# A change to a kernel

A Trainium2 kernel in Tile for eight cores. Each change is traced through the code before it is run; then its result is given, and at the end why.

## The inputs

From the reference program:

~~~python
D_MODEL = 1024
BATCH = 1
SEQ = 512
DEPTH = 1
SB_HEADS = 8
SB_HEAD_DIM = 64
SB_WIDTH = SB_HEADS * SB_HEAD_DIM
Q_BLOCK = 128
RW_HEADS = 8
RW_HEAD_DIM = 64
RW_WIDTH = RW_HEADS * RW_HEAD_DIM
DECAY_LORA = 64
ICLR_LORA = 64
GATE_LORA = 128
GN_EPS = 64e-5
D_FF = 4 * D_MODEL
PLE_DIM = 256
NORM_EPS = 1e-6
SB_COLS = 3 * SB_WIDTH
RW_COLS = 3 * RW_WIDTH + DECAY_LORA + ICLR_LORA + GATE_LORA
GATE_COLS = 2 * D_MODEL
IN_COLS = SB_COLS + RW_COLS + GATE_COLS
kernel_name = "hybrid_stickbreak_rwkv7_gated_block"
_drawn_inputs = setup_float32
def setup_float32(seed: int = 0) -> dict:
    key = jax.random.key(0)
    ks = jax.random.split(key, 26)
    nrm = lambda k, shape, fan_in: jax.random.normal(k, shape, jnp.float32) * (fan_in ** -0.5)
    gain = lambda k, shape: 1.0 + 0.02 * jax.random.normal(k, shape, jnp.float32)
    L = DEPTH
    return {
        "x": jax.random.normal(ks[0], (BATCH, SEQ, D_MODEL), jnp.float32),
        "p": jax.random.normal(ks[1], (DEPTH, BATCH, SEQ, PLE_DIM), jnp.float32),
        "attn_norm_g": gain(ks[2], (L, D_MODEL)),
        "w_in": nrm(ks[3], (L, D_MODEL, IN_COLS), D_MODEL),
        "shift_mu": jax.random.uniform(ks[4], (L, RW_COLS), jnp.float32, 0.0, 1.0),
        "decay_w0": jax.random.uniform(ks[5], (L, RW_WIDTH), jnp.float32, -3.0, 1.0),
        "decay_w2": 0.5 * nrm(ks[6], (L, DECAY_LORA, RW_WIDTH), DECAY_LORA),
        "iclr_a0": 0.1 * jax.random.normal(ks[7], (L, RW_WIDTH), jnp.float32),
        "iclr_a2": 0.5 * nrm(ks[8], (L, ICLR_LORA, RW_WIDTH), ICLR_LORA),
        "gate_g2": nrm(ks[9], (L, GATE_LORA, RW_WIDTH), GATE_LORA),
        "k_k": 0.85 + 0.02 * jax.random.normal(ks[10], (L, RW_WIDTH), jnp.float32),
        "k_a": gain(ks[11], (L, RW_WIDTH)),
        "r_k": 0.1 * jax.random.normal(ks[12], (L, RW_HEADS, RW_HEAD_DIM), jnp.float32),
        "ln_x_w": gain(ks[13], (L, RW_WIDTH)),
        "ln_x_b": 0.01 * jax.random.normal(ks[14], (L, RW_WIDTH), jnp.float32),
        "w_up_sb": nrm(ks[15], (L, SB_WIDTH, D_MODEL), SB_WIDTH),
        "w_up_rw": nrm(ks[16], (L, RW_WIDTH, D_MODEL), RW_WIDTH),
        "w_out": nrm(ks[17], (L, D_MODEL, D_MODEL), D_MODEL),
        "mlp_norm_g": gain(ks[18], (L, D_MODEL)),
        "w_ff1": nrm(ks[19], (L, D_MODEL, D_FF), D_MODEL),
        "w_ff2": nrm(ks[20], (L, D_FF, D_MODEL), D_FF),
        "ple_norm_g": gain(ks[21], (L, D_MODEL)),
        "w_ple_gate": nrm(ks[22], (L, D_MODEL, D_MODEL), D_MODEL),
        "w_ple_proj": nrm(ks[23], (L, PLE_DIM, D_MODEL), PLE_DIM),
        "final_norm_g": gain(ks[24], (D_MODEL,)),
    }
def setup_float32(seed=0):
    import zlib
    import numpy as np
    out = dict(_drawn_inputs(seed))
    spreads = {}
    factors = {'attn_norm_g': 4.111,
     'decay_w2': 4.08,
     'iclr_a0': 4.384,
     'k_k': 200.0,
     'k_a': 8.0,
     'ln_x_w': 200.0,
     'ln_x_b': 200.0,
     'mlp_norm_g': 23.814,
     'ple_norm_g': 200.0,
     'final_norm_g': 23.02,
     'p': 16.207,
     'w_ple_gate': 34.358,
     'w_ple_proj': 16.116}
    for name, (base, spread) in spreads.items():
        noise = np.random.default_rng([zlib.crc32(name.encode()), seed]).standard_normal(out[name].shape)
        drawn = base * np.exp(spread * noise) if base else spread * noise
        out[name] = __import__('jax').numpy.asarray(drawn.astype(out[name].dtype))
    for name, factor in factors.items():
        out[name] = (out[name] * factor).astype(out[name].dtype)
    return out
def setup_inputs():
    return {k: jnp.asarray(v).astype(jnp.bfloat16) for k, v in setup_float32(0).items()}
~~~

## The kernel

This version passes the check below. Parts that the changes do not touch are left out, as marked.

~~~python
import math
from contextlib import ExitStack
import numpy as np
import concourse.bass as bass
from concourse import mybir
ALU = mybir.AluOpType
ACT = mybir.ActivationFunctionType
BF = mybir.dt.bfloat16
F16 = mybir.dt.float16
F32 = mybir.dt.float32
F32R = mybir.dt.float32r
ALL = [list(range(8))]
CORES = ("core_a", "core_b", "hbm")
DC = math.exp(-0.5)
# ... lines 15 to 30 left out
def _tables():
# ... lines 32 to 35 left out
    cols["ident"] = (r == c).astype(np.float32)
    cols["up_strict"] = ((r < c) & same).astype(np.float32)
    cols["up_incl"] = ((r <= c) & same).astype(np.float32)
    cols["lo_strict"] = ((r > c) & same).astype(np.float32)
    cols["negtri"] = -(r >= c).astype(np.float32)
    cols["causal"] = (r < c).astype(np.float32)
    cols["negmask"] = -60000.0 * (r >= c).astype(np.float32)
    cols["bdones"] = same.astype(np.float32)
    cols["center"] = (r == c).astype(np.float32) - same / 64.0
    cols["mean"] = same / 64.0
    cols["lo1"] = (((r // 2) == (c // 2)) & (r > c)).astype(np.float32)
    for s in (1, 2, 4, 8, 16, 32):
        cols["up%d" % s] = (((r // (2 * s)) == (c // (2 * s))) & ((r // s) < (c // s))).astype(np.float32)
    cols["id64"] = 64.0 * (r == c)
    names = list(cols)
    return names, np.concatenate([cols[n] for n in names], axis=1).astype(np.float16)
def kernel(tc, ins, outs):
    nc = tc.nc
    out = outs[0]
    V, S, G, T = nc.vector, nc.scalar, nc.gpsimd, nc.tensor
    pid = nc.sync.partition_id()
    def mm(o, l, r, start=True, stop=True, **kw):
        return T.matmul(o, lhsT=l, rhs=r, start=start, stop=stop, **kw)
    with (
        tc.sbuf_pool(name="c", bufs=1) as cp,
        tc.sbuf_pool(name="w", bufs=1) as wp,
# ... lines 62 to 68 stand in the diff
        def bank(shape, nm):
            return ps.tile(shape, F32, name=nm, tag="bank")
        def abank(shape, nm):
            return pa_.tile(shape, F32, name=nm, tag="abank")
        NAT = "natural_log_exp_and_others"
        SIG = "sigmoid_and_others"
        S.preload_act_table_set(NAT)
        gains = cp.tile([128, 4, 8], BF, name="gains")
        mul_ = cp.tile([128, 2], BF, name="mul_")
        vec = cp.tile([64, 16], BF, name="vec")
        mu = ins["shift_mu"][0]
        ident = cp.tile([128, 128], F16, name="ident")
        G.memset(ident[:], 1.0)
        G.affine_select(out=ident[:], in_=ident[:], pattern=[[1, 128]], compare_op=ALU.is_equal,
                        fill=0.0, base=0, channel_multiplier=-1)
        xt = [dp.tile([128, 1024], BF, name=f"xt{i}", tag=f"xt{i}") for i in range(4)]
        for i in range(4):
            nc.sync.dma_start(out=xt[i][:], in_=ins["x"][0, 128 * i:128 * i + 128, :])
        S.dma_start(out=gains[:, 0, :], in_=ins["attn_norm_g"][0].rearrange("(p k) -> p k", k=8))
        S.dma_start(out=mul_[:], in_=mu[1536:1792].rearrange("(a p) -> p a", p=128))
        for j, o in enumerate((512, 0, 1024)):
            nc.sync.dma_start(out=vec[:, j:j + 1], in_=mu[bass.ds(pid * 64 + o, 64)].unsqueeze(1))
        w2a2 = cp.tile([128, 64], BF, name="w2a2")
        S.dma_start(out=w2a2[0:64, :], in_=ins["decay_w2"][0])
        S.dma_start(out=w2a2[64:128, :], in_=ins["iclr_a2"][0])
        for col, nm in ((3, "decay_w0"), (4, "iclr_a0"), (5, "k_k"), (6, "k_a")):
            G.dma_start(out=vec[:, col:col + 1], in_=ins[nm][0].unsqueeze(1))
        G.dma_start(out=vec[:, 8:9], in_=ins["r_k"][0, 0].unsqueeze(1))
        g2 = cp.tile([128, 64], BF, name="g2")
        G.dma_start(out=g2[:], in_=ins["gate_g2"][0])
        G.dma_start(out=vec[:, 9:10], in_=ins["ln_x_w"][0].unsqueeze(1))
        G.dma_start(out=vec[:, 10:11], in_=ins["ln_x_b"][0].unsqueeze(1))
        win = ins["w_in"][0].rearrange("(p kt) c -> p kt c", kt=8)
        wl = dp.tile([128, 8, 256], BF, name="wl")
        wk = dp.tile([128, 8, 64], BF, name="wk", tag="wk")
        wr = dp.tile([128, 8, 64], BF, name="wr", tag="wr")
        wv = dp.tile([128, 8, 64], BF, name="wv", tag="wv")
        wqk = dp.tile([128, 8, 128], BF, name="wqk")
        wav = dp.tile([128, 8, 64], BF, name="wav")
        wg = dp.tile([128, 8, 2, 128], BF, name="wg")
        nc.sync.dma_start(out=wl[:], in_=win[:, :, 3072:3328])
        nc.sync.dma_start(out=wk[:], in_=win[:, :, bass.ds(pid * 64 + 2048, 64)])
        nc.sync.dma_start(out=wr[:], in_=win[:, :, bass.ds(pid * 64 + 1536, 64)])
        nc.sync.dma_start(out=wv[:], in_=win[:, :, bass.ds(pid * 64 + 2560, 64)])
        names, tab = _tables()
        tab_d = nc.inline_tensor(tab, "consts_tab")
        tb = cp.tile([128, tab.shape[1]], F16, name="tb")
        nc.sync.dma_start(out=tb[:], in_=tab_d[:])
        M = {n: tb[:, 128 * i:128 * i + 128] for i, n in enumerate(names)}
        nc.sync.dma_start(out=wqk[:, :, 0:64], in_=win[:, :, bass.ds(pid * 64, 64)])
        nc.sync.dma_start(out=wqk[:, :, 64:128], in_=win[:, :, bass.ds(pid * 64 + 512, 64)])
        nc.sync.dma_start(out=wav[:], in_=win[:, :, bass.ds(pid * 64 + 1024, 64)])
        nc.sync.dma_start(out=wg[:, :, 0, :], in_=win[:, :, bass.ds(pid * 128 + 3328, 128)])
        nc.sync.dma_start(out=wg[:, :, 1, :], in_=win[:, :, bass.ds(pid * 128 + 4352, 128)])
        xo = lp.tile([64, 1024], BF, name="xo")
        nc.sync.dma_start(out=xo[:], in_=ins["x"][0, bass.ds(pid * 64, 64), :])
        po = lp.tile([64, 256], BF, name="po")
        nc.sync.dma_start(out=po[:], in_=ins["p"][0, 0])
        def wload(nm, src_ap, kt):
            t = wp.tile([128, kt, 1024 if kt != 8 or nm != "w_ff1" else 512], BF, name="t_" + nm)
            r = src_ap.rearrange("(kt p) c -> p kt c", p=128)
            for k in range(0, kt, 2):
# ... lines 131 to 133 left out
        for n, nm in enumerate(("mlp_norm_g", "ple_norm_g")):
            nc.sync.dma_start(out=gains[:, n + 1, :], in_=ins[nm][0].rearrange("(k p) -> p k", p=128))
        nc.sync.dma_start(out=gains[:, 3, :], in_=ins["final_norm_g"][:].rearrange("(k p) -> p k", p=128))
# ... lines 137 to 140 left out
        wpp = wload("w_ple_proj", ins["w_ple_proj"][0], 2)
        wpg = wload("w_ple_gate", ins["w_ple_gate"][0], 8)
        ones = cp.tile([128, 128], BF, name="ones")
        G.memset(ones[:], 1.0)
        nones = cp.tile([128, 128], F16, name="nones")
        G.memset(nones[:], -1.0)
        zeros = cp.tile([128, 128], F16, name="zeros")
        G.memset(zeros[:], 0.0)
        hT = [dp.tile([128, 8, 258], F16, name=f"hT{h}") for h in range(2)]
        G.memset(hT[0][:, :, 0:2], 0.0)
        epsb = cp.tile([128, 8], F32, name="epsb")
        for j, val in enumerate((64e-5 / 256, 1e-6, -math.log(8.0), 10.0 * math.log(2.0))):
            G.memset(epsb[:, j:j + 1], val)
        scm = cp.tile([128, 256], F32, name="scm")
        G.memset(scm[:], 1.0)
        G.memset(scm[:].rearrange("p (c t) -> p c t", t=64)[:, :, 0:1], 0.0)
        e1 = dp.tile([128, 4, 65], F32, name="e1")
        G.memset(e1[:, :, 0:1], 1.0)
# ... lines 159 to 282 stand in the diff
        V.scalar_tensor_tensor(bneg[:], kkn[:], -1.0, ic[:], op0=ALU.mult, op1=ALU.mult)
# ... lines 284 to 445 stand in the diff
                for j in range(4):
                    mm(ptm[:, g, j, :], src[hs, j, 128 * g:128 * g + 128], ident[hs, hs])
# ... lines 448 to 465 stand in the diff
            mm(pP[hs, g % 2], tt[:, g, 1, :], kbm[:, g, 1])
        dw = dp.tile([128, 4, 64], F32, name="dw")
        for h in range(2):
            hs = slice(64 * h, 64 * h + 64)
            G.tensor_tensor(dw[hs], ident[hs, hs].unsqueeze(1).broadcast_to([64, 4, 64]),
                            e1[hs, :, 64:65].broadcast_to([64, 4, 64]), op=ALU.mult)
        Pc = dp.tile([128, 4, 64], F16, name="Pc")
        V.tensor_tensor(Pc[:], pP[:].rearrange("p a b c -> p (a b) c"), dw[:], op=ALU.add)
        pQ = bank([128, 4, 64], "pQ")
        mm(pQ[:].rearrange("p a b -> p (a b)"), zeros[:], src[:, 0, :], skip_group_check=True)
        for c in range(7):
            n = c + 1
            hn = slice(64 * (n // 4), 64 * (n // 4) + 64)
            g, e = c // 2, c % 2
            mm(pQ[hn, n % 4, :], kbm[:, g, 0, e, :], rh[:, g, 2, :], start=False, skip_group_check=True)
            mm(pQ[hn, n % 4, :], kbm[:, g, 1, e, :], tt[:, g, 0, :], start=False, skip_group_check=True)
        pG = bank([128, 2, 128], "pG")
        for g in range(4):
            hs = slice(64 * (g // 2), 64 * (g // 2) + 64)
            mm(pG[hs, g % 2], tt[:, g, 1, :], ab[:, g, 1, :])
        Gc = dp.tile([128, 256], F16, name="Gc")
        V.tensor_tensor(Gc[:], pG[:].rearrange("p a b -> p (a b)"), ar[:, 1, :].bitcast(F32), op=ALU.add)
        pY = bank([128, 256], "pY")
        mm(pY[:], zeros[:], src[:, 0, :], skip_group_check=True)
        st = dp.tile([128, 4, 64], F16, name="st")
        for c in range(7):
            hc = slice(64 * (c // 4), 64 * (c // 4) + 64)
            n = c + 1
            hn = slice(64 * (n // 4), 64 * (n // 4) + 64)
            if c > 0:
                mm(pQ[hn, n % 4, :], Pc[hc, c % 4, :], st[hc, c % 4, :], start=False, skip_group_check=True)
            V.tensor_copy(st[hn, n % 4, :], pQ[hn, n % 4, :])
            ts = slice(64 * (n % 4), 64 * (n % 4) + 64)
            mm(pY[hn, ts], st[hn, n % 4, :], Gc[hn, ts], start=False, skip_group_check=True)
            if c < 4:
                g = c
                hs = slice(64 * (g // 2), 64 * (g // 2) + 64)
# ... lines 503 to 508 stand in the diff
        gg = dp.tile([128, 256], F32, name="gg", tag="wr")
        S.copy(gg[:], pg[:])
        pvb = bank([128, 4], "pvb")
        mm(pvb[:, 0:3], idup[:].rearrange("p a b -> p (a b)"), vec[:, 8:11])
# ... lines 513 to 530 stand in the diff
            o = lp.tile([128, 4, 64], F16, name=nm)
            r2 = recv[:].rearrange("p (k e) f -> p k e f", e=2)
            V.tensor_copy(o[0:64], r2[:, :, 0, :])
            S.copy(o[64:128], r2[:, :, 1, :])
            pu = bank([128, 8, 64], nm + "p")
            for ct in range(8):
                for kt in range(4):
                    mm(pu[:, ct, :], wt[:, kt, 128 * ct:128 * ct + 128], o[:, kt, :], start=kt == 0, stop=kt == 3)
            return pu
        ys = dp.tile([128, 256], F16, name="ys")
        V.tensor_copy(ys[:], pY[:])
        pc = bank([128, 256], "pc")
        mm(pc[:], M["center"], ys[:])
        sq = dp.tile([128, 256], BF, name="sq")
        S.square(sq[:], pc[:])
        pvv = bank([128, 256], "pvv")
        mm(pvv[:], M["mean"], sq[:])
        lv = dp.tile([128, 256], F32, name="lv", tag="kk2")
        S.activation(lv[:], pvv[:], ACT.Ln, bias=epsb[:, 0:1])
        rv = dp.tile([128, 256], F32, name="rv", tag="n2")
        S.activation(rv[:], lv[:], ACT.Exp, scale=-0.5)
        rg = dp.tile([128, 256], F32, name="rg", tag="rn")
        V.tensor_tensor(rg[:], rv[:], wgn[:], op=ALU.mult)
        o1 = dp.tile([128, 256], F32, name="o1", tag="sw")
        V.tensor_tensor(o1[:], pc[:], rg[:], op=ALU.mult)
        ow = dp.tile([64, 8, 64], F16, name="ow", tag="kkn")
        for h in range(2):
            hs = slice(64 * h, 64 * h + 64)
            V.tensor_tensor(ow[:, 4 * h:4 * h + 4, :], c4(o1[hs, :]), c4(bvg[hs, :]), op=ALU.add)
        owr = lp.tile([64, 8, 64], F16, name="owr")
        a2a(owr[:], ow[:], "R p S f -> S p R f")
        S.preload_act_table_set(SIG)
        gs = lp.tile([128, 2, 8, 64], F16, name="gs", tag="yr1")
        S.activation(gs[:], gr[:], ACT.Sigmoid)
        S.preload_act_table_set(NAT)
        pus = up(oar, wus, "osT")
        msb = lp.tile([128, 8, 64], F32, name="msb")
# ... lines 568 to 570 left out
        dp = tok.enter_context(tc.sbuf_pool(name="e", bufs=1, reuse_waits="tile"))
# ... lines 572 to 575 left out
        V.tensor_tensor(mg[:], mrw[:], msb[:], op=ALU.add)
        def proj(wt, rhs, nm):
            o = bank([128, 8, 64], nm)
            for ct in range(8):
                for kt in range(8):
                    mm(o[:, ct, :], wt[:, kt, 128 * ct:128 * ct + 128], rhs[:, kt, :], start=kt == 0, stop=kt == 7)
# ... lines 582 to 584 left out
        V.tensor_tensor(x1[:], px1[:], xoT[:], op=ALU.add)
        def norm(x, gi, nm, bias):
            sq = dp.tile([128, 8, 64], BF, name=nm + "q")
            S.square(sq[:], x[:])
            xg_ = dp.tile([128, 8, 64], F32, name=nm + "g")
            V.tensor_tensor(xg_[:], x[:], gf[:, gi, :].unsqueeze(2).broadcast_to([128, 8, 64]), op=ALU.mult)
            pss = bank([128, 64], nm + "p")
            for kt in range(8):
                mm(pss[:], ones[:], sq[:, kt, :], start=kt == 0, stop=kt == 7)
            l = dp.tile([128, 64], F32, name=nm + "l")
            S.activation(l[:], pss[:], ACT.Ln, scale=1.0 / 1024, bias=epsb[:, 1:2])
            r = dp.tile([128, 64], F32, name=nm + "r")
            if bias is None:
                S.activation(r[:], l[:], ACT.Exp, scale=-0.5)
            else:
                S.activation(r[:], l[:], ACT.Exp, scale=-0.5, bias=bias)
            h = dp.tile([128, 8, 64], F16, name=nm + "h")
            V.tensor_tensor(h[:], xg_[:], r[:].unsqueeze(1).broadcast_to([128, 8, 64]), op=ALU.mult)
            return h
        h2 = norm(x1, 1, "n2", epsb[:, 2:3])
        ha = lp.tile([128, 8, 8, 64], F16, name="ha", tag="big")
# ... lines 606 to 616 left out
        with tc.collective(replica_groups=ALL, shared_outs=[t[:] for t in yr], sems=4) as cc:
            def arrive(q):
                cc.wait_inc(cc.sems[q], inc, acquire=[yr[q][:]])
            for q in range(4):
                yq = dp.tile([128, 2, 512], F16, name=f"yq{q}")
                for c in range(2):
                    ct = 2 * q + c
# ... lines 624 to 630 left out
                inc = cc.remote_dma_broadcast_einops(yr[q][:], yq[:].rearrange("p c (s f) -> p c s f", s=8),
                                                     remote_sem=cc.sems[q], rearrange="R p c S f -> S p R c f")
# ... lines 633 to 657 left out
        for kt in range(8):
# ... lines 659 to 664 left out
        for a in range(2):
# ... lines 666 to 668 left out
            hs = slice(64 * a, 64 * a + 64)
# ... lines 670 to 679 left out
~~~

## The check

Each version is built for the chip and then run in the instruction-level simulator with its race detector on. The run must end, and the outputs must be finite and agree with the reference within bounds. A version can fail by a data race, a semaphore race, a deadlock, NaN or inf, wrong values, a read of memory that it has not written, or a refusal by the build. The simulator fills memory that was never written with NaN and refuses most reads of bytes that still belong to an earlier tile. Tile gives a tile its slot at its first write; tiles of one tag take their slots in the order in which the code first writes them, while other ready work may be reordered; a deadlock over slots is found when the kernel is built. The race detector takes semaphore waits and drains, with what follows from them, as order. Queue order serves between TensorE's matmuls and transposes, except in the row-tile case below; on another engine it does not order a compute instruction's write after an earlier compute instruction's read, whatever the distance. It also counts as data races, when nothing orders them, two engines on one PSUM bank and 32-partition quadrant, reads included; two matmuls from different row tiles of one tiling mode into one bank and quadrant; and two Pool instructions in which different Q7 cores both read or both write the same 16 partitions, the cores being counted from each operand's start partition. A wait on an engine's compute instruction covers its earlier compute instructions. Most reads of SBUF or PSUM bytes last written under another tensor's name are refused, padding included.

## Change 1, to the kernel above

~~~diff
--- before.py
+++ after.py
@@ -62,7 +62,7 @@
         tc.sbuf_pool(name="l", bufs=1) as lp,
         tc.psum_pool(name="ps", bufs=5) as ps,
         tc.psum_pool(name="pa", bufs=3) as pa_,
-        tc.manual_schedule(engines={mybir.EngineType.Activation}),
+        tc.manual_schedule(engines={mybir.EngineType.Activation, mybir.EngineType.DVE, mybir.EngineType.PE}),
     ):
         head = ExitStack()
         dp = head.enter_context(tc.sbuf_pool(name="d", bufs=1))
@@ -159,124 +159,154 @@
         kbm = dp.tile([128, 4, 2, 2, 64], F16, name="kbm")
         G.memset(kbm[:], 0.0)
         gf = cp.tile([128, 4, 8], F32, name="gf")
-        V.tensor_copy(gf[:, 0, :], gains[:, 0, :])
         muf = cp.tile([128, 2], F32, name="muf")
-        V.tensor_copy(muf[:], mul_[:])
         omu = cp.tile([128, 2], F32, name="omu")
-        V.tensor_scalar(omu[:], mul_[:], -1.0, 1.0, op0=ALU.mult, op1=ALU.add)
         idup = cp.tile([64, 2, 64], F16, name="idup")
-        V.tensor_copy(idup[:], ident[0:64, 0:64].unsqueeze(1).broadcast_to([64, 2, 64]))
         idr = cp.tile([128, 128], F32R, name="idr")
-        V.tensor_copy(idr[:], ident[:])
+        bdr = cp.tile([128, 128], F32R, name="bdr")
         ss = dp.tile([128, 4], F32, name="ss")
         rs = dp.tile([128, 4], F32, name="rs")
-        for i in range(4):
-            junk = dp.tile([128, 1024], BF, name="junk", tag="junk", bufs=1)
-            if i % 2 == 0:
-                S.activation(junk[:], xt[i][:], ACT.Square, accum_out=ss[:, i:i + 1])
-            else:
-                junk2 = dp.tile([128, 1024], BF, name="junk2", tag="junk2", bufs=1)
-                V.scalar_tensor_tensor(junk2[:], xt[i][:], 1.0, xt[i][:], op0=ALU.mult, op1=ALU.mult,
-                                       accum_out=ss[:, i:i + 1])
-            if i % 2 == 0:
-                continue
-            q = slice(i - 1, i + 1)
+        junk = [dp.tile([128, 1024], BF, name=f"junk{n}", tag=f"junk{n}") for n in range(2)]
+        dg = [dp.tile([128, 128], F16, name=f"dg{t}") for t in range(4)]
+        def sq_act(i):
+            S.activation(junk[0][:], xt[i][:], ACT.Square, accum_out=ss[:, i:i + 1])
+        def sq_dve(i):
+            V.scalar_tensor_tensor(junk[1][:], xt[i][:], 1.0, xt[i][:], op0=ALU.mult, op1=ALU.mult,
+                                   accum_out=ss[:, i:i + 1])
+        def rstd(q):
             S.activation(rs[:, q], ss[:, q], ACT.Ln, scale=1.0 / 1024, bias=epsb[:, 1:2])
             S.activation(rs[:, q], rs[:, q], ACT.Exp, scale=-0.5)
-            for t in (i - 1, i):
-                dg = dp.tile([128, 128], F16, name="dg", tag="dg", bufs=4)
-                V.tensor_scalar(dg[:], ident[:], rs[:, t:t + 1], None, op0=ALU.mult)
-                xv = xt[t][:].rearrange("p (c k) -> p k c", k=8)
-                for a in range(2):
-                    pt = abank([128, 4, 128], "pt")
-                    for k in range(4):
-                        mm(pt[:, k, :], xv[:, 4 * a + k, :], dg[:])
-                    h, o = t // 2, 128 * (t % 2) + 2
-                    dst = hT[h][:, 4 * a:4 * a + 4, o:o + 128]
-                    if a == 1 and t != 1:
-                        for k in range(4):
-                            S.mul(dst[:, k], pt[:, k, :], gf[:, 0, 4 + k:5 + k])
-                    else:
-                        V.tensor_tensor(dst, pt[:], gf[:, 0, 4 * a:4 * a + 4].unsqueeze(2).broadcast_to([128, 4, 128]),
-                                        op=ALU.mult)
-            if i == 1:
-                V.tensor_copy(hT[1][:, :, 0:2], hT[0][:, :, 256:258])
+        def diag(t):
+            V.tensor_scalar(dg[t][:], ident[:], rs[:, t:t + 1], None, op0=ALU.mult)
+        def transpose(t, a, on_act):
+            xv = xt[t][:].rearrange("p (c k) -> p k c", k=8)
+            pt = (abank if a else bank)([128, 4, 128], "pt")
+            for k in range(4):
+                mm(pt[:, k, :], xv[:, 4 * a + k, :], dg[t][:])
+            h, o = t // 2, 128 * (t % 2) + 2
+            dst = hT[h][:, 4 * a:4 * a + 4, o:o + 128]
+            if on_act:
+                for k in range(4):
+                    S.mul(dst[:, k], pt[:, k, :], gf[:, 0, 4 * a + k:4 * a + k + 1])
+            else:
+                V.tensor_tensor(dst, pt[:], gf[:, 0, 4 * a:4 * a + 4].unsqueeze(2).broadcast_to([128, 4, 128]),
+                                op=ALU.mult)
+        sq_act(0)
+        sq_dve(1)
+        V.tensor_copy(gf[:, 0, :], gains[:, 0, :])
+        rstd(slice(0, 2))
+        sq_act(2)
+        diag(0)
+        diag(1)
+        sq_act(3)
+        rstd(slice(2, 4))
+        transpose(0, 0, False)
+        transpose(0, 1, False)
+        transpose(1, 0, False)
+        transpose(1, 1, False)
+        V.tensor_copy(hT[1][:, :, 0:2], hT[0][:, :, 256:258])
+        diag(2)
+        diag(3)
+        transpose(2, 0, False)
+        transpose(2, 1, True)
+        transpose(3, 0, False)
+        transpose(3, 1, True)
         S.preload_act_table_set(SIG)
+        V.tensor_copy(muf[:], mul_[:])
+        V.tensor_scalar(omu[:], mul_[:], -1.0, 1.0, op0=ALU.mult, op1=ALU.add)
+        V.tensor_copy(idup[:], ident[0:64, 0:64].unsqueeze(1).broadcast_to([64, 2, 64]))
         vf = cp.tile([128, 16], F32, name="vf")
         om = cp.tile([128, 8], F32, name="om")
+        def shifter(col, src_, osrc, nm):
+            m = dp.tile([128, 2, 128], F32R, name=nm)
+            G.tensor_scalar(m[:, 0], ident[:], src_[:, col:col + 1], None, op0=ALU.mult)
+            G.tensor_scalar(m[:, 1], ident[:], osrc[:, col:col + 1], None, op0=ALU.mult)
+            return m
+        def lora_mm(c0, nm, mk):
+            u = mk([128, 512], nm)
+            for h in range(2):
+                for kt in range(8):
+                    mm(u[:, 256 * h:256 * h + 256], wl[:, kt, c0:c0 + 128], hT[h][:, kt, 2:258],
+                       start=kt == 0, stop=kt == 7)
+            raw = dp.tile([128, 514], F32R, name=nm + "r", tag="lorat", bufs=2)
+            S.copy(raw[:, 2:514], u[:])
+            return raw
+        def lora_shift(raw, m, nm, mk):
+            o = mk([128, 512], nm)
+            G.memset(raw[:, 0:2].bitcast(F32), 0.0)
+            mm(o[:], m[:, 1], raw[:, 2:514], start=True, stop=False)
+            mm(o[:], m[:, 0], raw[:, 1:513], start=False, stop=True)
+            return o
+        def half_mm(wt, nm, mk):
+            u = mk([128, 257], nm)
+            for h in range(2):
+                for kt in range(8):
+                    mm(u[64 * h:64 * h + 64, :], wt[:, kt, :], hT[h][:, kt, 1:258],
+                       start=kt == 0, stop=kt == 7)
+            raw = dp.tile([128, 258], F32R, name=nm + "r", tag="halfr", bufs=3)
+            S.copy(raw[:, 1:258], u[:])
+            return raw
+        def half_shift(raw, m, nm, mk):
+            o = mk([128, 256], nm)
+            mm(o[:], m[:, 1], raw[:, 2:258], start=True, stop=False)
+            mm(o[:], m[:, 0], raw[:, 1:257], start=False, stop=True)
+            return o
+        def c4(t):
+            return t.rearrange("p (c t) -> p c t", t=64)
+        shl = [shifter(n, muf, omu, f"shl{n}") for n in range(2)]
+        raw_wa = lora_mm(0, "xwa", bank)
         pvf = bank([128, 16], "pvf")
         mm(pvf[:, 0:7], idup[:].rearrange("p a b -> p (a b)"), vec[:, 0:7])
         V.tensor_copy(vf[:, 0:7], pvf[:, 0:7])
         V.tensor_scalar(om[:, 0:7], vf[:, 0:7], -1.0, 1.0, op0=ALU.mult, op1=ALU.add)
-        def lora_mm(c0, nm):
-            u = bank([128, 512], nm)
-            for h in range(2):
-                for kt in range(8):
-                    mm(u[:, 256 * h:256 * h + 256], wl[:, kt, c0:c0 + 128], hT[h][:, kt, 2:258],
-                       start=kt == 0, stop=kt == 7)
-            return u
-        def lora_shift(u, col, nm):
-            tmp = dp.tile([128, 513], F32, name=nm + "t", tag="lorat", bufs=1)
-            G.memset(tmp[:, 0:1], 0.0)
-            S.mul(tmp[:, 1:513], u[:], muf[:, col:col + 1])
-            us = dp.tile([128, 512], F32, name=nm + "s", tag="loras", bufs=1)
-            V.scalar_tensor_tensor(us[:], u[:], omu[:, col:col + 1], tmp[:, 0:512], op0=ALU.mult, op1=ALU.add)
-            return us
-        def half_mm(wt, nm):
-            u = bank([128, 257], nm)
-            for h in range(2):
-                for kt in range(8):
-                    mm(u[64 * h:64 * h + 64, :], wt[:, kt, :], hT[h][:, kt, 1:258],
-                       start=kt == 0, stop=kt == 7)
-            return u
-        def half_shift(u, col, nm):
-            tmp = dp.tile([128, 256], F32, name=nm + "t", tag="halft", bufs=2)
-            S.mul(tmp[:], u[:, 0:256], vf[:, col:col + 1])
-            us = dp.tile([128, 256], F32, name=nm + "s")
-            V.scalar_tensor_tensor(us[:], u[:, 1:257], om[:, col:col + 1], tmp[:], op0=ALU.mult, op1=ALU.add)
-            return us
-        def c4(t):
-            return t.rearrange("p (c t) -> p c t", t=64)
-        xwa = lora_shift(lora_mm(0, "xwa"), 0, "xwa")
+        shh = [shifter(n, vf, om, f"shh{n}") for n in range(3)]
+        raw_xg = lora_mm(128, "xg", abank)
+        xwa = lora_shift(raw_wa, shl[0], "xwas", bank)
         txw = dp.tile([128, 512], F16, name="txw")
         S.activation(txw[0:64, :], xwa[0:64, :], ACT.Tanh)
         V.tensor_copy(txw[64:128, :], xwa[64:128, :])
-        uk = half_shift(half_mm(wk, "uk"), 0, "uk")
+        raw_k = half_mm(wk, "uk", bank)
+        xg = lora_shift(raw_xg, shl[1], "xgs", abank)
         pw = bank([128, 256], "pw")
         for h in range(2):
             mm(pw[64 * h:64 * h + 64, :], w2a2[0:64, :], txw[0:64, 256 * h:256 * h + 256])
+        pa = bank([128, 256], "pa")
+        for h in range(2):
+            mm(pa[64 * h:64 * h + 64, :], w2a2[64:128, :], txw[64:128, 256 * h:256 * h + 256])
         sw = dp.tile([128, 256], F32, name="sw", tag="sw")
         S.activation(sw[:], pw[:], ACT.Sigmoid, bias=vf[:, 3:4])
-        pa = bank([128, 256], "pa")
-        for h in range(2):
-            mm(pa[64 * h:64 * h + 64, :], w2a2[64:128, :], txw[64:128, 256 * h:256 * h + 256])
+        cs = dp.tile([128, 256], F32, name="cs", tag="cs")
+        V.tensor_tensor_scan(cs[:], scm[:], sw[:], 0.0, op0=ALU.mult, op1=ALU.add)
         ic = dp.tile([128, 256], F32, name="ic")
         S.activation(ic[:], pa[:], ACT.Sigmoid, bias=vf[:, 4:5])
-        cs = dp.tile([128, 256], F32, name="cs", tag="cs")
-        V.tensor_tensor_scan(cs[:], scm[:], sw[:], 0.0, op0=ALU.mult, op1=ALU.add)
-        xgu = lora_mm(128, "xg")
-        xg = lora_shift(xgu, 1, "xg")
         sxg = dp.tile([128, 512], F16, name="sxg")
         S.activation(sxg[:], xg[:], ACT.Sigmoid)
         S.preload_act_table_set(NAT)
-        S.activation(e1[:, :, 1:65], c4(cs[:]), ACT.Exp, scale=-DC)
+        uk = half_shift(raw_k, shh[0], "uks", bank)
+        raw_r = half_mm(wr, "ur", bank)
         kk2 = dp.tile([128, 256], F32R, name="kk2", tag="kk2")
         S.activation(kk2[:], uk[:], ACT.Square, scale=vf[:, 5:6])
-        bdr = cp.tile([128, 128], F32R, name="bdr")
         V.tensor_copy(bdr[:], M["bdones"])
-        pn = bank([128, 256], "pn")
+        V.tensor_copy(idr[:], ident[:])
+        raw_v = half_mm(wv, "uv", bank)
+        pn = abank([128, 256], "pn")
         mm(pn[:], bdr[:], kk2[:])
         n2 = dp.tile([128, 256], F32, name="n2", tag="n2")
         V.tensor_scalar(n2[:], pn[:], 1e-24, None, op0=ALU.max)
-        e2 = dp.tile([128, 256], F32, name="e2")
-        S.activation(e2[:], cs[:], ACT.Exp, scale=DC)
         S.activation(n2[:], n2[:], ACT.Ln, scale=float(2.0 ** 20))
         rn = dp.tile([128, 256], F32, name="rn", tag="rn")
         S.activation(rn[:], n2[:], ACT.Exp, scale=-0.5, bias=epsb[:, 3:4])
-        ur = half_shift(half_mm(wr, "ur"), 1, "ur")
-        uv = half_shift(half_mm(wv, "uv"), 2, "uv")
+        S.activation(e1[:, :, 1:65], c4(cs[:]), ACT.Exp, scale=-DC)
+        e2 = dp.tile([128, 256], F32, name="e2")
+        S.activation(e2[:], cs[:], ACT.Exp, scale=DC)
+        t1 = dp.tile([128, 256], F32, name="t1", tag="wk")
+        V.tensor_scalar(t1[:], ic[:], vf[:, 6:7], om[:, 6:7], op0=ALU.mult, op1=ALU.add)
+        ke = dp.tile([128, 256], F32, name="ke")
+        V.tensor_tensor(ke[:], uk[:], t1[:], op=ALU.mult)
         kkn = dp.tile([128, 256], F32, name="kkn", tag="kkn")
         V.scalar_tensor_tensor(kkn[:], uk[:], vf[:, 5:6], rn[:], op0=ALU.mult, op1=ALU.mult)
+        ur = half_shift(raw_r, shh[1], "urs", bank)
+        uvp = half_shift(raw_v, shh[2], "uvs", abank)
         ar = dp.tile([128, 2, 256], F32R, name="ar")
         V.tensor_tensor(c4(ar[:, 0, :]), c4(kkn[:]), e1[:, :, 0:64], op=ALU.mult)
         bneg = dp.tile([128, 256], F32, name="bneg")
@@ -284,162 +314,110 @@
         bt = dp.tile([128, 256], F32R, name="bt")
         V.tensor_tensor(bt[:], bneg[:], e2[:], op=ALU.mult)
         V.scalar_tensor_tensor(c4(ar[:, 1, :]), c4(ur[:]), 1.0 / 16, e1[:, :, 1:65], op0=ALU.mult, op1=ALU.mult)
-        gt = dp.tile([128, 2, 512], F16, name="gt", tag="junk")
-        for a in range(2):
+        rke = dp.tile([128, 256], F32R, name="rke")
+        V.tensor_tensor(rke[:], ur[:], ke[:], op=ALU.mult)
+        src = dp.tile([128, 4, 256], F16, name="src", tag="junk1")
+        S.copy(src[:, 1, :], uvp[:])
+        gt = dp.tile([128, 2, 512], F16, name="gt", tag="junk0")
+        def gate(a):
             pgt = abank([128, 512], "pgt")
             for h in range(2):
                 for kt in range(8):
-                    mm(pgt[:, 256 * h:256 * h + 256], wg[:, kt, a, :], hT[h][:, kt, 2:258], start=kt == 0, stop=kt == 7)
+                    mm(pgt[:, 256 * h:256 * h + 256], wg[:, kt, a, :], hT[h][:, kt, 2:258],
+                       start=kt == 0, stop=kt == 7)
             S.copy(gt[:, a, :], pgt[:])
         pqk = abank([128, 512], "pqk")
         for h in range(2):
             for kt in range(8):
                 mm(pqk[:, 256 * h:256 * h + 256], wqk[:, kt, :], hT[h][:, kt, 2:258], start=kt == 0, stop=kt == 7)
-        pva = abank([128, 4, 64], "pva")
-        for i in range(4):
-            for kt in range(8):
-                mm(pva[:, i, :], hT[i // 2][:, kt, 2 + 128 * (i % 2):130 + 128 * (i % 2)], wav[:, kt, :], start=kt == 0, stop=kt == 7)
         qT = dp.tile([64, 512], F16, name="qT")
         kT = dp.tile([64, 512], F16, name="kT")
         S.mul(qT[:], pqk[0:64, :], 0.125)
         S.copy(kT[:], pqk[64:128, :])
-        va = dp.tile([128, 4, 64], F16, name="va")
-        S.copy(va[:], pva[:])
         mar = tb[:, 128:384].rearrange("p (a t) -> p a t", a=2)
         ab = dp.tile([128, 4, 2, 128], F16, name="ab")
         ak = dp.tile([128, 4, 2, 128], F16, name="ak")
-        al = dp.tile([128, 4, 128], F16, name="al")
         def mb(n, k):
             return M[n].unsqueeze(1).broadcast_to([128, k, 128])
         tm = [dp.tile([128, 2, 128], F16, name=f"tm{h}") for h in range(2)]
         tmT = [dp.tile([128, 2, 128], F16, name=f"tmT{h}") for h in range(2)]
         LEV = (2, 4, 8, 16, 32)
         msk = [{s: dp.tile([128, 2, 128], F16, name=f"msk{h}_{s}") for s in LEV} for h in range(2)]
+        kt_ = dp.tile([128, 256], F32R, name="kt_")
+        pls, pbs = [], []
         for h in range(2):
             hs = slice(64 * h, 64 * h + 64)
-            q = slice(2 * h, 2 * h + 2)
             pl = bank([128, 2, 128], "pl")
             pb = bank([128, 2, 2, 128], "pb")
             for g in range(2):
                 ts = slice(128 * g, 128 * g + 128)
-                mm(pb[:, g], bt[hs, ts], ar[hs, :, ts])
+                mm(pl[:, g], ar[hs, 0, ts], bt[hs, ts])
             for g in range(2):
                 ts = slice(128 * g, 128 * g + 128)
-                mm(pl[:, g], ar[hs, 0, ts], bt[hs, ts])
-            V.tensor_tensor(ab[:, q], pb[:], mar.unsqueeze(1).broadcast_to([128, 2, 2, 128]), op=ALU.mult)
-            V.tensor_tensor(al[:, q], pl[:], mb("lo_strict", 2), op=ALU.mult)
+                mm(pb[:, g], bt[hs, ts], ar[hs, :, ts])
+            pls.append(pl)
+            pbs.append(pb)
+        for h in range(2):
+            q = slice(2 * h, 2 * h + 2)
+            V.tensor_tensor(tm[h][:], pls[h][:], mb("lo1", 2), op=ALU.mult)
+            V.tensor_tensor(ab[:, q], pbs[h][:], mar.unsqueeze(1).broadcast_to([128, 2, 2, 128]), op=ALU.mult)
+            V.tensor_tensor(tm[h][:], tm[h][:], mb("ident", 2), op=ALU.add)
             V.tensor_tensor(msk[h][2][:], ab[:, q, 0, :], mb("up2", 2), op=ALU.mult)
-            V.tensor_tensor(tm[h][:], al[:, q], mb("lo1", 2), op=ALU.mult)
-            V.tensor_tensor(tm[h][:], tm[h][:], mb("ident", 2), op=ALU.add)
             V.tensor_tensor(tmT[h][:], ab[:, q, 0, :], mb("up1", 2), op=ALU.mult)
             V.tensor_tensor(tmT[h][:], tmT[h][:], mb("ident", 2), op=ALU.add)
-        for s in LEV[1:]:
+            G.tensor_tensor(msk[h][4][:], ab[:, q, 0, :], mb("up4", 2), op=ALU.mult)
+        G.tensor_tensor(kt_[:], ke[:], e2[:], op=ALU.mult)
+        for s in LEV[2:]:
             for h in range(2):
                 G.tensor_tensor(msk[h][s][:], ab[:, 2 * h:2 * h + 2, 0, :], mb("up%d" % s, 2), op=ALU.mult)
-        def attention():
-            sps, ws = {}, {}
-            for j in (3, 2, 1, 0):
-                n = 512 - 128 * j
-                pz = abank([128, 512], f"pz{j}")
-                z = pz[:, 0:n]
-                mm(z, kT[:, 128 * j:128 * j + 128], qT[:, 128 * j:512], skip_group_check=True)
-                az = dp.tile([128, 512], F32, name="az", tag=f"xt{j % 2}")
-                S.activation(az[:, 0:n], z, ACT.Abs)
-                yield
-                S.activation(az[:, 0:n], az[:, 0:n], ACT.Exp, scale=-1.0)
-                yield
-                S.activation(az[:, 0:n], az[:, 0:n], ACT.Ln, bias=1.0)
-                sp = dp.tile([128, n], F16, name=f"sp{j}")
-                V.scalar_tensor_tensor(sp[:], z, 0.0, az[:, 0:n], op0=ALU.max, op1=ALU.add)
-                V.tensor_tensor(sp[:, 0:128], sp[:, 0:128], M["causal"], op=ALU.mult)
-                sps[j] = sp
-                mm(z, M["negtri"], sp[:], start=False, skip_group_check=True)
-                mm(pz[:, 0:128], M["ident"], M["negmask"], start=False, skip_group_check=True)
-                for jj in range(j + 1, 4):
-                    mm(pz[:, 128 * (jj - j):n], nones[:], sps[jj][:], start=False, skip_group_check=True)
-                yield
-                w = dp.tile([128, n], F16, name=f"wt{j}")
-                S.activation(w[:], z, ACT.Exp)
-                ws[j] = w
-                yield
-            po_ = abank([64, 512], "po_")
-            for j in range(4):
-                mm(po_[:, 128 * j:512], va[:, j, :], ws[j][:], start=j == 0, stop=j == 3, skip_group_check=True)
-            S.copy(oa[:].rearrange("p a b -> p (a b)"), po_[:])
-            yield
+        va = dp.tile([128, 4, 64], F16, name="va")
         oa = dp.tile([64, 8, 64], F16, name="oa")
-        att = attention()
-        for s in LEV:
-            pz = [bank([128, 2, 128], f"pzz{h}") for h in range(2)]
-            zs = [dp.tile([128, 2, 128], F16, name="z", tag=f"z{h}", bufs=2) for h in range(2)]
-            for h in range(2):
-                for g in range(2):
-                    mm(pz[h][:, g], msk[h][s][:, g, :], tm[h][:, g, :])
-                V.tensor_tensor(zs[h][:], pz[h][:], mb("ident", 2), op=ALU.add)
-            for h in range(2):
-                pt2 = bank([128, 2, 2, 128], f"pt2{h}")
-                for g in range(2):
-                    mm(pt2[:, 0, g], zs[h][:, g, :], tmT[h][:, g, :])
-                if s < 32:
-                    for g in range(2):
-                        mm(pt2[:, 1, g], tmT[h][:, g, :], zs[h][:, g, :])
-                ntT = dp.tile([128, 2, 128], F16, name="ntT", tag=f"ntT{h}", bufs=2)
-                S.copy(ntT[:], pt2[:, 0])
-                if s < 32:
-                    nt = dp.tile([128, 2, 128], F16, name="nt", tag=f"nt{h}", bufs=2)
-                    V.tensor_copy(nt[:], pt2[:, 1])
-                    tm[h] = nt
-                tmT[h] = ntT
-            next(att, None)
-            next(att, None)
-        def a2a(dst, src_ap, pat):
-            with tc.collective(replica_groups=ALL, shared_outs=[dst], sems=1) as cc:
-                inc = cc.remote_dma_broadcast_einops(dst, src_ap, remote_sem=cc.sems[0], rearrange=pat)
-                cc.wait_inc(cc.sems[0], inc, acquire=[dst])
-        def gather(dst, src_ap, pat):
-            with tc.collective(replica_groups=ALL, shared_outs=[dst], sems=1) as cc:
-                inc = cc.remote_dma_broadcast_einops(dst, src_ap, remote_sem=cc.sems[0], repeat=pat)
-                cc.wait_inc(cc.sems[0], inc, acquire=[dst])
-        gr = lp.tile([128, 2, 8, 64], F16, name="gr")
-        a2a(gr[:], gt[:].rearrange("p g (s f) -> p g s f", s=8), "R p g S f -> S p g R f")
-        V.tensor_copy(gf[:, 1:4, :], gains[:, 1:4, :])
-        pxo = abank([128, 8, 64], "pxo")
-        for ct in range(8):
-            mm(pxo[:, ct, :], xo[:, 128 * ct:128 * ct + 128], M["ident"][0:64, 0:64])
-        xoT = lp.tile([128, 8, 64], F32, name="xoT")
-        S.copy(xoT[:], pxo[:])
-        ppo = abank([128, 2, 64], "ppo")
-        for ct in range(2):
-            mm(ppo[:, ct, :], po[:, 128 * ct:128 * ct + 128], M["ident"][0:64, 0:64])
-        poT = lp.tile([128, 2, 64], BF, name="poT")
-        S.copy(poT[:], ppo[:])
-        pj = abank([128, 8, 64], "pj")
-        for ct in range(8):
-            for kt in range(2):
-                mm(pj[:, ct, :], wpp[:, kt, 128 * ct:128 * ct + 128], poT[:, kt, :], start=kt == 0, stop=kt == 1)
-        pjs = lp.tile([128, 8, 64], F32, name="pjs")
-        S.copy(pjs[:], pj[:])
-        t1 = dp.tile([128, 256], F32, name="t1", tag="wk")
-        V.tensor_scalar(t1[:], ic[:], vf[:, 6:7], om[:, 6:7], op0=ALU.mult, op1=ALU.add)
-        ke = dp.tile([128, 256], F32, name="ke")
-        V.tensor_tensor(ke[:], uk[:], t1[:], op=ALU.mult)
-        kt_ = dp.tile([128, 256], F32R, name="kt_")
-        V.tensor_tensor(kt_[:], ke[:], e2[:], op=ALU.mult)
+        sps, ws, azs, pzs = {}, {}, {}, {}
+        def att_z(j):
+            n = 512 - 128 * j
+            pzs[j] = abank([128, 512], f"pz{j}")
+            mm(pzs[j][:, 0:n], kT[:, 128 * j:128 * j + 128], qT[:, 128 * j:512], skip_group_check=True)
+        def att_abs(j):
+            n = 512 - 128 * j
+            azs[j] = dp.tile([128, 512], F32, name="az", tag=f"xt{j % 2}")
+            S.activation(azs[j][:, 0:n], pzs[j][:, 0:n], ACT.Abs)
+        def att_exp(j):
+            az = azs[j][:, 0:512 - 128 * j]
+            S.activation(az, az, ACT.Exp, scale=-1.0)
+        def att_ln(j):
+            az = azs[j][:, 0:512 - 128 * j]
+            S.activation(az, az, ACT.Ln, bias=1.0)
+        def att_sp(j):
+            n = 512 - 128 * j
+            sp = dp.tile([128, n], F16, name=f"sp{j}")
+            V.scalar_tensor_tensor(sp[:], pzs[j][:, 0:n], 0.0, azs[j][:, 0:n], op0=ALU.max, op1=ALU.add)
+            G.tensor_tensor(sp[:, 0:128], sp[:, 0:128], M["causal"], op=ALU.mult)
+            sps[j] = sp
+        def att_acc(j):
+            n = 512 - 128 * j
+            pz = pzs[j]
+            mm(pz[:, 0:128], M["ident"], M["negmask"], start=False, skip_group_check=True)
+            for jj in range(j + 1, 4):
+                mm(pz[:, 128 * (jj - j):n], nones[:], sps[jj][:], start=False, skip_group_check=True)
+            mm(pz[:, 0:n], M["negtri"], sps[j][:], start=False, skip_group_check=True)
+        def att_w(j):
+            n = 512 - 128 * j
+            ws[j] = dp.tile([128, n], F16, name=f"wt{j}")
+            S.activation(ws[j][:], pzs[j][:, 0:n], ACT.Exp)
+        att_z(3)
+        att_abs(3)
+        att_exp(3)
+        att_ln(3)
+        rh = dp.tile([128, 4, 3, 64], F16, name="rh")
         wc = e1[:, :, 64:65].broadcast_to([128, 4, 64])
-        src = dp.tile([128, 4, 256], F16, name="src")
-        G.tensor_copy(src[:, 0, :], ar[:, 0, :].bitcast(F32))
-        G.tensor_copy(src[:, 1, :], uv[:])
-        V.tensor_tensor(c4(src[:, 2, :]), c4(kt_[:].bitcast(F32)), wc, op=ALU.mult)
-        V.tensor_tensor(c4(src[:, 3, :]), c4(bt[:].bitcast(F32)), wc, op=ALU.mult)
-        for h in range(2):
+        def k_pairs(h):
             hs = slice(64 * h, 64 * h + 64)
             pk = bank([128, 2, 2, 128], "pk")
             for g in range(2):
                 ts = slice(128 * g, 128 * g + 128)
                 mm(pk[:, g], kt_[hs, ts], ar[hs, :, ts])
             V.tensor_tensor(ak[:, 2 * h:2 * h + 2], pk[:], mar.unsqueeze(1).broadcast_to([128, 2, 2, 128]), op=ALU.mult)
-        rh = dp.tile([128, 4, 3, 64], F16, name="rh")
-        for h in range(2):
+        def tokmaj(h):
             hs = slice(64 * h, 64 * h + 64)
             ptm = bank([128, 2, 4, 64], "ptm")
             for g in range(2):
@@ -448,18 +426,66 @@
             q = slice(2 * h, 2 * h + 2)
             S.copy(rh[:, q, 1:3, :], ptm[:, :, 0:2, :])
             V.tensor_copy(kbm[0:64, q, :, 0, :], ptm[0:64, :, 2:4, :])
-            V.tensor_copy(kbm[64:128, q, :, 1, :], ptm[64:128, :, 2:4, :])
+            S.copy(kbm[64:128, q, :, 1, :], ptm[64:128, :, 2:4, :])
+        def va_proj():
+            pva = abank([128, 4, 64], "pva")
+            for i in range(4):
+                for kt in range(8):
+                    mm(pva[:, i, :], hT[i // 2][:, kt, 2 + 128 * (i % 2):130 + 128 * (i % 2)], wav[:, kt, :],
+                       start=kt == 0, stop=kt == 7)
+            S.copy(va[:], pva[:])
+        def sources():
+            V.tensor_copy(src[:, 0, :], ar[:, 0, :].bitcast(F32))
+            V.tensor_tensor(c4(src[:, 2, :]), c4(kt_[:].bitcast(F32)), wc, op=ALU.mult)
+            G.tensor_tensor(c4(src[:, 3, :]), c4(bt[:].bitcast(F32)), wc, op=ALU.mult)
+        fill = {
+            2: [lambda: (att_sp(3), att_z(2), att_abs(2)), lambda: (att_acc(3), att_exp(2), att_ln(2)),
+                lambda: (sources(), gate(0))],
+            4: [lambda: (att_sp(2), att_w(3)), lambda: (att_z(1), att_abs(1)),
+                lambda: (att_acc(2), att_exp(1), k_pairs(0))],
+            8: [lambda: (att_ln(1), att_w(2)), lambda: (att_sp(1), gate(1)), lambda: (k_pairs(1), att_z(0))],
+            16: [lambda: (att_acc(1), att_abs(0)), lambda: (att_exp(0), att_w(1)), lambda: (att_ln(0), tokmaj(0))],
+            32: [lambda: (att_sp(0), va_proj()), lambda: att_acc(0), lambda: (att_w(0), tokmaj(1))],
+        }
+        for s in LEV:
+            pz = [bank([128, 2, 128], f"pzz{h}") for h in range(2)]
+            zs = [dp.tile([128, 2, 128], F16, name="z", tag=f"z{h}", bufs=2) for h in range(2)]
+            for h in range(2):
+                if h == 1:
+                    mm(pz[h][:], M["ident"], mb("ident", 2), start=True, stop=False, skip_group_check=True)
+                for g in range(2):
+                    mm(pz[h][:, g], msk[h][s][:, g, :], tm[h][:, g, :], start=h == 0, stop=True,
+                       skip_group_check=h == 1)
+            V.tensor_tensor(zs[0][:], pz[0][:], mb("ident", 2), op=ALU.add)
+            S.copy(zs[1][:], pz[1][:])
+            fill[s][0]()
+            pt2 = [bank([128, 2, 2, 128], f"pt2{h}") for h in range(2)]
+            for h in range(2):
+                if s < 32:
+                    for g in range(2):
+                        mm(pt2[h][:, 1, g], tmT[h][:, g, :], zs[h][:, g, :])
+                for g in range(2):
+                    mm(pt2[h][:, 0, g], zs[h][:, g, :], tmT[h][:, g, :])
+            fill[s][1]()
+            for h in range(2):
+                if s < 32:
+                    nt = dp.tile([128, 2, 128], F16, name="nt", tag=f"nt{h}", bufs=2)
+                    V.tensor_copy(nt[:], pt2[h][:, 1])
+                    tm[h] = nt
+                ntT = dp.tile([128, 2, 128], F16, name="ntT", tag=f"ntT{h}", bufs=2)
+                S.copy(ntT[:], pt2[h][:, 0])
+                tmT[h] = ntT
+            fill[s][2]()
         pav = bank([128, 4, 64], "pav")
         for g in range(4):
             mm(pav[:, g, :], ak[:, g, 0, :], rh[:, g, 2, :])
         V.tensor_copy(rh[:, :, 0, :], pav[:])
-        next(att, None)
         tt = dp.tile([128, 4, 2, 64], F16, name="tt")
         for h in range(2):
             ptt = bank([128, 2, 2, 64], "ptt")
             for g in range(2):
                 mm(ptt[:, g], tmT[h][:, g, :], rh[:, 2 * h + g, 0:2, :])
-            V.tensor_copy(tt[:, 2 * h:2 * h + 2], ptt[:])
+            (S.copy if h else V.tensor_copy)(tt[:, 2 * h:2 * h + 2], ptt[:])
         pP = bank([128, 2, 2, 64], "pP")
         for g in range(4):
             hs = slice(64 * (g // 2), 64 * (g // 2) + 64)
@@ -503,6 +529,37 @@
                 ts = slice(128 * (g % 2), 128 * (g % 2) + 128)
                 mm(pY[hs, ts], rh[:, g, 2, :], ak[:, g, 1, :], start=False, skip_group_check=True)
                 mm(pY[hs, ts], tt[:, g, 0, :], ab[:, g, 1, :], start=False, skip_group_check=True)
+        po_ = abank([64, 512], "po_")
+        for j in range(4):
+            mm(po_[:, 128 * j:512], va[:, j, :], ws[j][:], start=j == 0, stop=j == 3, skip_group_check=True)
+        S.copy(oa[:].rearrange("p a b -> p (a b)"), po_[:])
+        def a2a(dst, src_ap, pat):
+            with tc.collective(replica_groups=ALL, shared_outs=[dst], sems=1) as cc:
+                inc = cc.remote_dma_broadcast_einops(dst, src_ap, remote_sem=cc.sems[0], rearrange=pat)
+                cc.wait_inc(cc.sems[0], inc, acquire=[dst])
+        def gather(dst, src_ap, pat):
+            with tc.collective(replica_groups=ALL, shared_outs=[dst], sems=1) as cc:
+                inc = cc.remote_dma_broadcast_einops(dst, src_ap, remote_sem=cc.sems[0], repeat=pat)
+                cc.wait_inc(cc.sems[0], inc, acquire=[dst])
+        gr = lp.tile([128, 2, 8, 64], F16, name="gr")
+        a2a(gr[:], gt[:].rearrange("p g (s f) -> p g s f", s=8), "R p g S f -> S p g R f")
+        V.tensor_copy(gf[:, 1:4, :], gains[:, 1:4, :])
+        pxo = abank([128, 8, 64], "pxo")
+        for ct in range(8):
+            mm(pxo[:, ct, :], xo[:, 128 * ct:128 * ct + 128], M["ident"][0:64, 0:64])
+        xoT = lp.tile([128, 8, 64], F32, name="xoT")
+        S.copy(xoT[:], pxo[:])
+        ppo = abank([128, 2, 64], "ppo")
+        for ct in range(2):
+            mm(ppo[:, ct, :], po[:, 128 * ct:128 * ct + 128], M["ident"][0:64, 0:64])
+        poT = lp.tile([128, 2, 64], BF, name="poT")
+        S.copy(poT[:], ppo[:])
+        pj = abank([128, 8, 64], "pj")
+        for ct in range(8):
+            for kt in range(2):
+                mm(pj[:, ct, :], wpp[:, kt, 128 * ct:128 * ct + 128], poT[:, kt, :], start=kt == 0, stop=kt == 1)
+        pjs = lp.tile([128, 8, 64], F32, name="pjs")
+        S.copy(pjs[:], pj[:])
         pg = bank([128, 256], "pg")
         for h in range(2):
             mm(pg[64 * h:64 * h + 64, :], g2[:], sxg[:, 256 * h:256 * h + 256])
@@ -513,18 +570,14 @@
         V.tensor_copy(vf[:, 8:11], pvb[:, 0:3])
         rkm = cp.tile([128, 128], F32R, name="rkm")
         V.tensor_scalar(rkm[:], M["bdones"], vf[:, 8:9], None, op0=ALU.mult)
-        rke = dp.tile([128, 256], F32R, name="rke", tag="cs")
-        V.tensor_tensor(rke[:], ur[:], ke[:], op=ALU.mult)
         pbn = bank([128, 256], "pbn")
         mm(pbn[:], rkm[:], rke[:])
         bv = dp.tile([128, 256], F32, name="bv", tag="wv")
-        V.tensor_tensor(bv[:], pbn[:], uv[:], op=ALU.mult)
+        V.tensor_tensor(bv[:], pbn[:], src[:, 1, :], op=ALU.mult)
         bvg = dp.tile([128, 256], F32, name="bvg")
         V.scalar_tensor_tensor(bvg[:], bv[:], vf[:, 10:11], gg[:], op0=ALU.add, op1=ALU.mult)
         wgn = dp.tile([128, 256], F32, name="wgn")
         V.tensor_scalar(wgn[:], gg[:], vf[:, 9:10], None, op0=ALU.mult)
-        for _ in att:
-            pass
         oar = lp.tile([64, 8, 64], F16, name="oar")
         a2a(oar[:], oa[:], "R p S f -> S p R f")
         def up(recv, wt, nm):
~~~

### Trace

1. The diff in order.
- `manual_schedule` gains DVE and PE.
- Head: `junk0`/`junk1` tags, four `dg` tiles, `transpose` over `bank`/`abank`.
- Token shift: moved to PE as fp32r diagonal matmuls (`shifter`, `lora_shift`, `half_shift`; tags `lorat` x2, `halfr` x3). `uk`, `ur`, `uvp`, `xwa`, `xg` become PSUM tiles.
- `t1`, `ke`, `rke` move up; `src` takes tag `junk1`, `gt` takes `junk0`.
- `al` goes; `tm` is masked from `pl`. Some masks and `kt_` go to Pool.
- The attention generator becomes functions run from `fill`.
- The inversion loop adds the identity for h=1 by matmul.
- `po_`, the collectives helpers and `pxo`/`ppo`/`pj` move after the chunk loop; `bv` reads `src[:, 1, :]`.

2. Head. `sq_act(0)` and `sq_dve(1)` fill `ss` columns 0 and 1; `rstd(slice(0, 2))` reads both. `sq_act(2)`, `sq_act(3)` come before `rstd(slice(2, 4))`. `gf[:, 0, :]` is written before the first `transpose`. t=1 writes columns 130 to 257 of `hT[0]`, and the copy into `hT[1][:, :, 0:2]` reads 256:258 after both halves. Every column is covered.

3. Does the shift read unwritten bytes? Lora: `raw[:, 2:514]` is copied and `raw[:, 0:2]` is memset; the reads are 2:514 and 1:513, so token 0 sees the zero in column 1. Half: `raw[:, 1:258]` holds u columns 0..256; reads 2:258 (current) and 1:257 (previous). Column 0 is never read. `m[:, 1]` carries 1-mu and `m[:, 0]` carries mu, which matches the old formula. Two lora tiles have two slots and three half tiles have three, so no slot is reused. The memset goes through `bitcast(F32)` on an fp32r tile; the printed lines show no rule against it, and 0.0 needs no rounding.

4. PSUM operands. `ke` is PSUM `uk` with SBUF `t1`; `kkn` is `uk` with `rn`; `ar[:, 1]` is `ur` with `e1`; `rke` is `ur` with `ke`; `tm` is `pls` with a table. Each Vector instruction has one PSUM tensor, the limit the Trainium skill's PSUM page gives. Pool receives only SBUF, among others `ke`, `e2`, `ab`, `sp`, `bt`, `e1`. The old Pool copy of `uv` became `S.copy(src[:, 1, :], uvp[:])`, so Pool does not touch the PSUM tile.

5. Does `bank` (5 slots) deadlock with PE in fixed order? Before the pairs, `xwa`, `pvf`, `xwas`, `uk`, `pw`, `pa`, `uks`, `ur`, `uv`, `urs` come in turn, and each raw tile is evacuated by an ACT copy that waits on nothing later. `uks` lives until `kkn`; `urs` until `rke`. The four `pl`/`pb` tiles depend on `bt`, which follows `kkn`, so `uks` is free and at most `urs` plus four are live. In a level: two `pzz` and two `pt2`, four. `k_pairs` and `tokmaj` take one more only in `fill[s][2]`, after the `nt`/`ntT` copies are issued. No cycle.

6. `abank` (3 slots), by trips. s=2: z3 and z2 live, `gate(0)` third. s=4: `att_w(3)` frees z3, and the gate copy is already queued, so z1 has a slot. s=8: `att_w(2)` precedes `gate(1)`, which precedes z0: live z1, pgt, z0. s=16: w1 frees z1. s=32: z0 and `pva`. Then `po_`. The V and ACT orders agree with these, for example ln(2) in `fill[2][1]` before sp(2) in `fill[4][0]`. `az` tags: az1 takes `xt1` after sp(3) read az3; az0 takes `xt0` after sp(2). Closed.

7. Attention accumulation. `att_z` starts its group and sets the bits of columns 0:n; `att_sp` reads the scores before `att_acc`, which adds the mask, the later blocks and `negtri` with `start=False`. Each z tile owns its bank, so no other `start` clears it. `att_w(j)` always follows `att_acc(j)`.

8. Inversion. h=1: `mm(pz[h][:], M["ident"], mb("ident", 2), start=True, stop=False...)` writes the identity into both blocks, then each g adds. The copy then equals the old sum. h=0 keeps `start=True` and the DVE add. `tm` from `lo1` lies inside `lo_strict`, since one 2-block sits inside one 64-block. At s=32 `pt2[:, 1]` is neither written nor read.

9. Reused tags. `wk` goes to `t1` after `half_mm(wk)`, which precedes `ke`. `junk1` is last touched by `sq_dve(1)` and `junk0` by `sq_act(3)`, both long before `src` and `gt`. All are 2048 bytes, `wk`/`t1` 1024. Space: shifters +5120 and `rke` +1024; `al` -1024, `src` -2048, the half tiles -2024, lora +12: about +1 KiB, small.

10. Pool cores. `dw` for h=1 reads `ident[64:128]` and `e1[64:128]` starting at partition 64, hence by cores 0 to 3. The new `shifter` reads of `ident` and the new `src[:, 3, :]` read of `e1` start at 0, hence by cores 4 to 7 there. Ordered? In program order, G's causal product for sp(0) waits on V's sp(0); V's `kbm` copy from `tokmaj(0)` stands before that, behind a PE matmul that waited on Pool's `src[:, 3]`. So a `dw` issued after sp(0) is ordered after these reads. Pool is not in the manual set, and `dw` needs only `ident` and `e1`, so an early placement is conceivable. An early `dw` is covered for `shl` and `shh[0]` through PE and ACT, but not plainly for `shh[1]`, `shh[2]`. The printed lines do not fix the placement. This stays open as a possible data race.

11. Precision: `bv` uses fp16 v instead of fp32; the rounding is near 2^-11, of the kind already taken for `rh`. ACT sets: Tanh and Sigmoid stand between the SIG and NAT preloads, Exp and Ln after NAT.

12. Weighing. No certain fault is found: slots, coverage, operands and algebra close. The riskiest new access is the Pool read of `e1` in `sources()` beside `dw`, closed in written order by the sp(0) wait chain, with an early `dw` as the residual. The forecast is a pass, a data race being the next most likely outcome.

Verdict before the run: it passes the check (chance of passing: 60 in 100).

### Result

The version passed the check.

## Why change 1 passed

A near version read memory that it had not written, or went out of bounds:

~~~text
concourse.bass_interp.WorkerFailure: Worker process crashed during simulation: 1 (exit code 1), 2 (exit code 1), 3 (exit code 1), 4 (exit code 1), 5 (exit code 1), 6 (exit code 1), 7 (exit code 1), 8 (exit code 1)
Worker 1 raised RuntimeError: Attempt to read data for sbuf tensor gf_220 (id: 42) accessed memory that's uninitialized
(The other workers' errors are in this exception's `raised`, and on stderr.)
~~~

From that version to this one:

~~~diff
--- before.py
+++ after.py
@@ -544,4 +544,5 @@
         gr = lp.tile([128, 2, 8, 64], F16, name="gr")
         a2a(gr[:], gt[:].rearrange("p g (s f) -> p g s f", s=8), "R p g S f -> S p g R f")
+        V.tensor_copy(gf[:, 1:4, :], gains[:, 1:4, :])
         pxo = abank([128, 8, 64], "pxo")
         for ct in range(8):
~~~

`gf` is filled in two parts. Near the head, `V.tensor_copy(gf[:, 0, :], gains[:, 0, :])` serves the `transpose` scalings. Columns 1 to 3 get their bytes only from `V.tensor_copy(gf[:, 1:4, :], gains[:, 1:4, :])`, which the change deletes from its old place before `t1` and writes again after the chunk loop, behind the `gr` exchange. Its source is complete: the `gains` loads fill `n + 1` for two norms and index 3 for `final_norm_g`.

The readers come later. `norm` multiplies by `gf[:, gi, :]`, and `norm(x1, 1, "n2", epsb[:, 2:3])` is the first printed one. DVE is now scheduled by hand, so the copy stands ahead of that multiply in the written DVE order, and Tile tracks the dependency.

The near version differs by that one line and stopped with `sbuf tensor gf_220` "accessed memory that's uninitialized". The message names the tensor but not the reader; likely it is the `xg_` multiply of `norm` with `gi` 1. The deciding rule, in the stated check and the message, is that most reads of bytes never written are refused, this one among them. Column 0 being written does not help columns 1 to 3.

On a chip. No chip run of this version is shown, and a pass in the simulator leaves that open.

The trace in hindsight. The forecast was right, and steps 3 to 8 close the slots, coverage and algebra soundly. But no step followed the deleted and re-added `gf[:, 1:4, :]` copy: step 2 settles only `gf[:, 0, :]`, so the place where the near version broke went unchecked.

Step 1 is false in "Some masks and `kt_` go to Pool": the level masks 4, 8, 16 and 32 were already `G.tensor_tensor` under `LEV[1:]`. What moves to Pool is `kt_`, the causal product on `sp` and `src[:, 3, :]`.

The doubt left open in step 10, an early `dw` beside `shh[1]` and `shh[2]`, is settled for the schedule built: the detector reported nothing. Other placements were not run. The byte sum in step 9 recounts to 1060.

To carry over. When a change moves whole blocks past each other, list each deleted write of a tile filled in parts and find where every part is written again before its first reader; here `gf` columns 1 to 3 hung on one moved line.
